# A change to a kernel

A Trainium2 kernel in Tile. Each change is traced through the code before it is run; then its result is given, and at the end why.

## The inputs

From the reference program:

~~~python
D_MODEL = 1024
BATCH = 1
SEQ = 128
DEPTH = 2
DEC_BATCH = 1
DEC_SEQ = 1024
PAST_LEN = 128
GRID_W = 64
D_MIX = D_MODEL
N_DIR = 2
RW_HEADS = 4
RW_HEAD = 64
RW_W = RW_HEADS * RW_HEAD
RW_DECAY_RANK = 64
RW_A_RANK = 64
RW_GATE_RANK = 128
RW_GN_EPS = 64e-5
RW_IN = 3 * RW_W + N_DIR * RW_DECAY_RANK + N_DIR * RW_A_RANK + RW_GATE_RANK
MLA_HEADS = 8
MLA_NOPE = 64
MLA_ROPE = 32
MLA_V = 64
MLA_Q_RANK = 256
MLA_KV_RANK = 128
MLA_W = MLA_HEADS * MLA_V
MLA_SCALE = (MLA_NOPE + MLA_ROPE) ** -0.5
ROPE_BASE = 10000.0
ROPE_AXIS_PAIRS = MLA_ROPE // 4
Q_BLOCK = 128
GM_GROUPS = 4
GM_GROUP_W = 64
GM_W = GM_GROUPS * GM_GROUP_W
CHUNK = 128
N_IN = RW_IN + MLA_Q_RANK + MLA_KV_RANK + MLA_ROPE + 2 * GM_W
D_FF = -(-8 * D_MODEL // (3 * 256)) * 256
ALPHA = (2 * DEPTH) ** 0.25
BETA = (8 * DEPTH) ** -0.25
F32 = jnp.float32
kernel_name = 'hybrid_rwkv7_mla_gmlp_diffusion_step'
~~~

The reference program's inputs, by name, type and shape:

~~~text
x_prompt: float32 [1, 128, 1024]
x_sample: float32 [1, 1024, 1024]
cache_ckv: float32 [1, 2, 128, 128]
cache_krope: float32 [1, 2, 128, 32]
state_rwkv: float32 [1, 2, 2, 4, 64, 64]
c: float32 [1, 1024]
c_ctx: float32 [1024]
ada_w: float32 [2, 1024, 6144]
ada_b: float32 [2, 6144]
w_in: float32 [2, 1024, 2080]
rw_conv: float32 [2, 3, 1152]
rw_w0: float32 [2, 2, 256]
rw_w2: float32 [2, 2, 64, 256]
rw_a0: float32 [2, 2, 256]
rw_a2: float32 [2, 2, 64, 256]
rw_g2: float32 [2, 128, 256]
rw_kk: float32 [2, 256]
rw_ka: float32 [2, 256]
rw_rk: float32 [2, 4, 64]
rw_gn_g: float32 [2, 256]
rw_gn_b: float32 [2, 256]
mla_q_norm: float32 [2, 256]
mla_q_up: float32 [2, 256, 768]
mla_kv_norm: float32 [2, 128]
mla_kv_up: float32 [2, 128, 1024]
gm_norm_g: float32 [2, 256]
gm_norm_b: float32 [2, 256]
gm_ws: float32 [2, 4, 128, 128]
gm_bs: float32 [2, 4, 128]
w_out: float32 [2, 1024, 1024]
ln1_g: float32 [2, 1024]
ln1_b: float32 [2, 1024]
ffn_w_in: float32 [2, 1024, 5632]
ffn_w_out: float32 [2, 2816, 1024]
ln2_g: float32 [2, 1024]
ln2_b: float32 [2, 1024]
~~~

## The kernel

This version passes the check below. Parts that the changes do not touch are left out, as marked.

~~~python
import math
from contextlib import ExitStack
import numpy as np
import concourse.bass as bass
import concourse.tile as tile
from concourse import mybir
F32 = mybir.dt.float32
F32R = mybir.dt.float32r
AF = mybir.ActivationFunctionType
ALU = mybir.AluOpType
AX = mybir.AxisListType
PSUM = bass.MemoryType.PSUM
DRAM = bass.MemoryType.DRAM
D = 1024
KD = D // 128
DEPTH = 2
T_LAT, T_CTX = 1024, 128
T = T_LAT + T_CTX
NT = T // 128
BLK = 384
NB = T // BLK
RW_IN = 1152
N_IN = 2080
D_FF = 2816
NF = D_FF // 128
ALPHA = (2 * DEPTH) ** 0.25
# ... lines 27 to 33 stand in the diff
_o = 0
for _n, _r in VECS:
    VOFF[_n] = _o
    _o += _r
NVEC = _o
# ... lines 39 to 43 left out
def host_constants():
# ... lines 45 to 61 left out
    cos = np.concatenate([cos, np.ones((T_CTX, 16), np.float32)], 0)
    sin = np.concatenate([sin, np.zeros((T_CTX, 16), np.float32)], 0)
    rq = np.stack([np.tile(cos.T, (8, 1)), np.tile(sin.T, (8, 1))], 1)
    rk = np.concatenate([cos, sin], 1).reshape(NT, 128, 32).transpose(1, 0, 2)
    return {"k_consts": out, "k_ropeq": np.ascontiguousarray(rq), "k_ropek": np.ascontiguousarray(rk)}
class Net:
    def __init__(self, ctx, tc, I, O, depth=DEPTH, dbg=None):
        self.ctx, self.tc, self.nc, self.I, self.O, self.depth, self.dbg = ctx, tc, tc.nc, I, O, depth, dbg
        self.uid = 0
        self.order = (0, 1, 2)
        self.flip = 0
    def pool(self, name, side=None, space=None, bufs=1):
# ... lines 74 to 76 left out
        if space is not None:
            kw["space"] = space
        st = ExitStack()
        p = st.enter_context(self.tc.tile_pool(**kw))
        return p, st.close
    def t(self, pool, shape, tag, dt=F32, bufs=None):
        self.uid += 1
        kw = dict(tag=tag, name=f"{tag}_{self.uid}")
        if bufs:
            kw["bufs"] = bufs
        return pool.tile(shape, dt, **kw)
    def psum(self, stream="ps"):
        b = self.banks[stream]
        b.append(b.pop(0))
        return self.t(self.ps, [128, 512], f"b{b[-1]}")
    def streams(self, **banks):
        self.banks = {k: [int(b) for b in x] for k, x in banks.items()}
    def mm3(self, out, terms):
        n = len(terms)
        mm = self.nc.tensor.matmul
        for i, (ah, al, bh, bl) in enumerate(terms):
# ... lines 98 to 111 left out
    def dump(self, name, ap):
        if self.dbg is not None and name in self.O:
            self.nc.sync.dma_start(self.O[name], ap)
    def setup(self):
        nc = self.nc
        self.const, c0 = self.pool("const")
        self.ps, c1 = self.pool("ps", space=PSUM)
        self.streams(ps="0123", bg="67", mp="45")
# ... lines 120 to 131 left out
        self.yd = d([128, 8, T], "yd")
# ... lines 133 to 136 left out
        self.vd = d([10, 128, 512], "vd")
        self.qd = d([8, 97, 2, T], "qd")
        self.kd = d([8, 64, 2, NK], "kd")
        self.krd = d([32, 2, NK], "krd")
        self.rkd = d([128, 4, T], "rkd")
# ... lines 142 to 157 left out
        self.xbd = [self.t(self.dram, [2, 2, 8, 4160], f"xbd{k}") for k in range(4)]
# ... lines 159 to 178 left out
    def ada(self, l, n, pool, tag="bg", ring=None, rows=1):
# ... lines 180 to 191 left out
        part = n // 2
        if part in (2, 5):
# ... lines 194 to 205 left out
        if part in (2, 5):
# ... lines 207 to 230 left out
    def to_h(self, i, rows, h, cols, tmp, bufs=2, halves=(0, 4), eng=None, act=False):
# ... lines 232 to 235 left out
        for k0 in halves:
            p = self.psum("bg")
            f = self.t(tmp, [128, 4, 128], "hf", bufs=bufs)
            for k in range(4):
                kk = k0 + k
                nc.tensor.transpose(p[:, 128 * k:128 * k + 128], rows[:, 128 * kk:128 * kk + 128], self.ident)
            for k in range(4):
                kk = k0 + k
# ... lines 244 to 251 left out
    def load(self, src, a, b, ring=None):
        r = self.raw(a * b, ring)
        v = r.rearrange("p (a b) -> p a b", a=a)
        for dst, s in src if isinstance(src, list) else [(slice(0, b), src)]:
            self.nc.sync.dma_start(v[:, :, dst], s)
        return r
    def split_w(self, r, a, tiles=None, eng=None, parts=1):
# ... lines 259 to 266 left out
        return self.split_w(self.load(src, a, b), a, eng=self.nc.vector if a == KD else None)
# ... lines 268 to 277 left out
    def project_a(self, l, tmp, ada=None, rows=None):
# ... lines 279 to 283 left out
        def part(b, ps, e):
            hh, hl = self.h[b]
            wh, wl = w[e]
            for j, p in enumerate(ps):
                s = slice(128 * j, 128 * j + 128)
                for k in range(4):
                    for n, (x, y) in enumerate(((hh, wh), (hh, wl), (hl, wh))):
                        nc.tensor.matmul(p, x[:, 4 * e + k, s], y[:, k], start=(e + k + n == 0), stop=(e == 1 and k == 3 and n == 2))
# ... lines 292 to 318 left out
    def project_cols(self, l, tmp, tmp2):
# ... lines 320 to 326 left out
        hv = self.t(tmp2, [128, 8], "rhv")
# ... lines 328 to 351 left out
        def values(ct, zc):
            for d in range(2):
                x = zc
                if d == 1:
                    x = self.t(tmp, [128, T], "kk", bufs=2)
                    nc.gpsimd.tensor_copy(x, zc[:, ::-1])
                o = self.t(tmp, [128, NT, 128], "kk", bufs=2)
                for i0 in range(0, NT, 3):
                    p = self.psum("bg")
                    for i in range(3):
                        nc.tensor.transpose(p[:, 128 * i:128 * i + 128], x[:, 128 * (i0 + i):128 * (i0 + i) + 128], self.ident)
                    self.copy(o[:, i0:i0 + 3].rearrange("p a b -> p (a b)"), p[:, 0:BLK])
                for half in range(2):
                    for h in range(2):
                        nc.scalar.dma_start(self.vtd[d, h, :, half::2, ct], o[64 * half:64 * half + 64, :, 64 * h:64 * h + 64])
        for mp in (2, 3, 1, 0, 4):
            n = 256 if mp < 4 else 128
            wh, wl = self.w_in_chunk(l, 256 * mp, n)
            for mi in range(n // 128):
# ... lines 371 to 403 left out
                if m in (2, 3):
                    kk = self.t(tmp, [128, T], "kk", bufs=2)
# ... lines 406 to 491 left out
    def mla_prep(self, l):
# ... lines 493 to 510 left out
        for i in range(NT):
# ... lines 512 to 531 left out
            co = ropek[:, i, 0:16].rearrange("p (o c) -> p o c", o=1).to_broadcast([128, 2, 16])
            si = ropek[:, i, 16:32].rearrange("p (o c) -> p o c", o=1).to_broadcast([128, 2, 16])
            k0, k1 = (kr[:, a].rearrange("p (a c) -> p a c", a=2) for a in range(2))
            nc.gpsimd.tensor_tensor(k0, x2, co, op=ALU.mult)
            nc.gpsimd.tensor_tensor(k1, x2, si, op=ALU.mult)
            nc.gpsimd.tensor_tensor(kr[:, 0, 0:16], kr[:, 0, 0:16], kr[:, 1, 16:32], op=ALU.subtract)
            nc.gpsimd.tensor_tensor(kr[:, 0, 16:32], kr[:, 0, 16:32], kr[:, 1, 0:16], op=ALU.add)
# ... lines 539 to 566 left out
        for pr in range(4):
            w = slice(128 * pr, 128 * pr + 128)
            for c0, n in ((0, 512), (512, 512), (1024, 256)):
# ... lines 570 to 574 left out
                for e in range(2):
                    nc.sync.dma_start(self.kd[2 * pr + e, :, :, s], o[64 * e:64 * e + 64].bitcast(F32))
        for g0 in range(0, 10, 2):
# ... lines 578 to 583 left out
            nc.sync.dma_start(self.vd[g0:g0 + 2].rearrange("g p n -> p g n"), o)
# ... lines 585 to 600 left out
        for b in range(NB):
# ... lines 602 to 608 left out
            for pr in range(4):
                p = up(wn, (slice(None), slice(2 * pr, 2 * pr + 2)), "p h n -> p (h n)")
                o = self.t(kp, [128, 2, BLK], "qo", F32R, bufs=2)
                self.split(o[:, 0], o[:, 1], p[:, 0:BLK])
                for e in range(2):
                    nc.sync.dma_start(self.qd[2 * pr + e, 0:64, :, bs], o[64 * e:64 * e + 64].bitcast(F32))
            for hg in range(2):
# ... lines 616 to 621 left out
                nc.gpsimd.tensor_tensor(f, f, g, op=ALU.add)
                o = self.t(kp, [128, 2, BLK], "qo", F32R, bufs=2)
                self.split(o[:, 0], o[:, 1], f, nc.gpsimd)
                for e in range(4):
                    nc.sync.dma_start(self.qd[4 * hg + e, 64:96, :, bs], o[32 * e:32 * e + 32].bitcast(F32))
        close_k()
        close_q()
    def mla(self, l, ap):
        nc = self.nc
        def load(h, q0, kT):
            lat = q0 < T_LAT
            nq = 512 if lat else 128
            nt = nq // 128
# ... lines 635 to 641 stand in the diff
            def score(p, i, k0, n):
                nc.tensor.matmul(p[:, 0:n], qT[0][:, 128 * i:128 * i + 128], kT[0][:, k0:k0 + n], start=True, stop=True)
            def wide(i, c):
                p = self.psum("as")
                score(p, i, 512 * c, 512)
                nc.vector.tensor_reduce(mx[:, i, c:c + 1], p, axis=AX.X, op=ALU.max)
            def narrow():
                p = self.psum("as")
                for i in range(nt):
                    score(p[:, 128 * i:], i, T if lat else T_LAT, 128)
                nc.vector.tensor_reduce(mx[:, 0:nt, 2] if lat else eye[:, m:m + 1], p[:, 0:nq].rearrange("p (i k) -> p i k", i=nt), axis=AX.X, op=ALU.max)
                if lat:
                    nc.vector.tensor_reduce(eye[:, m:m + nt], mx[:, 0:nt], axis=AX.X, op=ALU.max)
            def last():
                p = self.psum("as")
                for i in range(nt):
                    nc.tensor.matmul(p[0:97, 128 * i:128 * i + 128], eye[:, m + i - 96:m + i + 1], eye[:, 0:128], start=True, stop=True)
                nc.scalar.mul(qT[0][96:97, 0:nq], p[96:97, 0:nq], -1.0)
            steps = [lambda i=i, c=c: wide(i, c) for i in range(nt) for c in range(2)] if lat else []
            return qT, [*steps, narrow, last]
        def scores(kT, qT, kt_, nq, P):
            ks = slice(128 * kt_, 128 * kt_ + 128)
            p = self.psum("as")
            self.mm3(p[:, 0:nq], [(kT[0][:, ks], kT[1][:, ks], qT[0], qT[1])])
            nc.scalar.activation(P[:, 0:nq], p[:, 0:nq], AF.Exp, scale=MLA_SCALE)
        def finish(h, q0, nq, po, acc):
            w = min(nq, 256)
            parts = range(nq // w)
# ... lines 670 to 692 stand in the diff
        nc.vector.memset(ones, 1.0)
        q_tiles = {x: [self.t(ap, [NQR, 2, nq], f"qT{x}{i}", F32R) for i in range(n)] for x, nq, n in (("", 512, 3), ("c", 128, 2))}
        k_tiles = [self.t(ap, [NQR, 2, NK], f"kT{i}", F32R) for i in range(2)]
        for t in [*k_tiles, *q_tiles[""], *q_tiles["c"]]:
            nc.gpsimd.memset(t[96:128].bitcast(F32), 0.0)
        for t in k_tiles:
# ... lines 699 to 705 stand in the diff
                return []
# ... lines 707 to 731 stand in the diff
                    scores(kT, qT, k, 512, P)
                    if k:
                        nc.gpsimd.tensor_tensor(acc, Ps[0] if k == 1 else acc, P, op=ALU.add)
                    for f in todo[:1]:
                        f()
                    todo = todo[1:]
                ctx = blocks[n][0] if g == 4 and len(blocks[n]) > 1 else None
                if ctx:
                    accc = self.t(ap, [128, 128], "accc", bufs=2)
                    scores(kT, ctx[1], 8, 128, accc)
                for f in todo:
                    f()
                yield
                if before:
                    before()
                def products(h=h, q0=q0, vt=vt, acc=acc, po=po, Ps=Ps, kts=kts, ctx=ctx):
                    if not po:
                        po.append(self.psum("po"))
                    for k in kts:
                        for i in range(2):
# ... lines 752 to 771 stand in the diff
        nc.gpsimd.dma_start(g2, self.I["rw_g2"][l])
        hv = self.t(rp, [128, 4], "rhv")
        nc.vector.tensor_scalar(hv[:, 0:2], self.v(l, "rw_ka", 0, 2), -1.0, None, op0=ALU.mult)
        nc.vector.tensor_scalar(hv[:, 2:4], self.v(l, "rw_ka", 0, 2), -1.0, 1.0, op0=ALU.mult, op1=ALU.add)
# ... lines 776 to 778 left out
        Q = self.t(rp, [128, 8, 64], "Q")
        nc.gpsimd.memset(Q, 0.0)
        sl = self.t(rp, [64, 2, 4, 64], "so")
        for d in range(2):
            nc.gpsimd.dma_start(sl[:, d], self.I["state_rwkv"][0, l, d].rearrange("h v k -> v h k"))
        p = self.psum("rc")
        for ct in range(2):
            for d in range(2):
                nc.tensor.transpose(p[:, 64 * (2 * ct + d):64 * (2 * ct + d) + 64], sl[:, d, 2 * ct:2 * ct + 2].rearrange("p a b -> p (a b)"), self.ident[0:64, 0:64])
        S_lat = self.t(rp, [128, 2, 2, 64], "S", bufs=3)
        nc.vector.tensor_copy(S_lat.rearrange("p c u v -> p (c u v)"), p[:, 0:256])
        state = {True: None, False: S_lat}
# ... lines 791 to 861 stand in the diff
                    for ct in range(2):
# ... lines 863 to 923 stand in the diff
            for ct in range(2):
                for u in range(2):
                    for h in range(2):
                        nc.tensor.matmul(ps[h][:, 2 * ct + u], BK[u][rows[h], 2 * j + ct, bks[h]], AR[u][rows[h], 2 * j + ct], start=True, stop=True)
            for h in range(2):
                nc.vector.tensor_tensor(M1[:, h, 2 * j:2 * j + 2].rearrange("p c u t -> p (c u) t"), ps[h], self.mask.rearrange("p (o t) -> p o t", o=1).to_broadcast([128, 4, 128]), op=ALU.mult)
            yield
        ps = [self.psum("ra") for _ in range(2)]
        for cj in range(4):
            for u in range(2):
                for h in range(2):
                    o = 64 * (2 * cj + u)
# ... lines 936 to 942 stand in the diff
        full = lambda a: a[:, 0:4096].rearrange("j (s t) -> s j t", t=64)
# ... lines 944 to 971 stand in the diff
        L = lambda j, rg, g, c: M1[rg, 1 - g, j // 2, j % 2, c]
        half = lambda a, h: a.rearrange("p j (b h t) -> p j b h t", b=2, h=2)[:, :, :, h]
        jg = [(j, g) for j in range(8) for g in range(2)]
        def bank():
            return self.psum("ra")[:, 0:256].rearrange("p (j b t) -> p j b t", b=2, t=16)
        p = bank()
        for j, g in jg:
            nc.tensor.matmul(p[rows[g], j], L(j, rows[g], g, slice(0, 64)), half(xz[rows[g], 0], 0)[:, j], start=True, stop=True)
        m = half(self.q1.rearrange("p (o t) -> p o t", o=1), 0)
        nc.vector.tensor_tensor(half(Q, 0), p, m.to_broadcast([128, 8, 2, 16]), op=ALU.mult)
        yield
        p = self.psum("ra").rearrange("p (x j b t) -> p x j b t", x=2, b=2, t=16)
        for j, g in jg:
            nc.tensor.matmul(p[rows[g], 0, j], xz[rows[g], 1, j], half(Q[rows[g]], 0)[:, j], start=True, stop=True)
            nc.tensor.matmul(p[rows[g], 1, j], Q[rows[g], j], half(xz[rows[g], 1], 1)[:, j], start=True, stop=True)
        for x in range(2):
            nc.vector.tensor_tensor(half(xz[:, x], x), half(xz[:, x], x), p[:, x], op=ALU.add)
        yield
        A, B = ([slice(64 * g + o, 64 * g + o + 32) for g in range(2)] for o in (0, 32))
        q = self.psum("ra")[:, 0:256].rearrange("p (j t) -> p j t", t=32)
        for j, g in jg:
            nc.tensor.matmul(q[B[g], j], L(j, A[g], g, slice(32, 64)), xz[A[g], 0, j, 0:32], start=True, stop=True, tile_position=(64 * g, 64 * g + 32))
        Q2 = self.t(rp, [128, 8, 32], "Q2")
        nc.vector.tensor_copy(Q2[B[0]], q[B[0]])
        nc.scalar.copy(Q2[B[1]], q[B[1]])
        yield
        q = self.psum("ra")[:, 0:256].rearrange("p (j t) -> p j t", t=32)
        for j, g in jg:
# ... lines 1000 to 1006 stand in the diff
        rows = (slice(0, 64), slice(64, 128))
        oth = (slice(64, 128), slice(0, 64))
        gu = [(g, ct, u, rows[g]) for ct in range(2) for u in range(2) for g in range(2)]
        p4 = lambda p: p[:, 0:256].rearrange("p (c u t) -> p c u t", c=2, u=2)
        for j in range(2):
            S = state[is_ctx]
            p = p4(self.psum("rc"))
            for g, ct, u, rg in gu:
                h, ro, cj = 1 - g, oth[g], 2 * j + ct
                nc.tensor.matmul(p[rg, ct, u], M1[ro, h, cj, u, 0:64], UV[ro, h, u, cj, :], start=True, stop=(S is None))
                if S is not None:
                    nc.tensor.matmul(p[rg, ct, u], AR[u][ro, cj, 0:64], S[ro, ct, u, :], start=False, stop=True)
            R = self.t(rp, [128, 2, 2, 64], "R", bufs=2)
            nc.scalar.copy(R, p)
            yield
            p = p4(self.psum("rc"))
# ... lines 1023 to 1025 left out
            nc.scalar.copy(UV[0:64, 1, :, js].rearrange("p u c v -> p c u v"), p[0:64])
            nc.vector.tensor_copy(UV[64:128, 0, :, js].rearrange("p u c v -> p c u v"), p[64:128])
            yield
            p = self.psum("rc")
            ps_, po = (p[:, a:a + 256].rearrange("p (c u t) -> p c u t", c=2, u=2) for a in (0, 256))
            for h, ct, u, rg in gu:
                nc.tensor.matmul(ps_[rg, ct, u], BT[:, h, 2 * j + ct, u, :], UV[:, h, u, 2 * j + ct, :], start=True, stop=True, skip_group_check=True)
            for n, (h, ct, u, rg) in enumerate(gu):
                nc.tensor.matmul(po[rg, ct, u], UV[:, h, u, 2 * j + ct, :], M1[:, h, 2 * j + ct, u, 64:128], start=(n < 2 or S is None), stop=(S is None), skip_group_check=True)
            if S is not None:
                for h, ct, u, rg in gu:
                    nc.tensor.matmul(po[rg, ct, u], S[rg, ct, u, :], AR[u][rg, 2 * j + ct, 64:128], start=False, stop=True, skip_group_check=True)
            Sn = self.t(rp, [128, 2, 2, 64], "S", bufs=3)
            pc = EP[:, :, 2 * j:2 * j + 2].rearrange("p u (c o) -> p c u o", o=1).to_broadcast([128, 2, 2, 64])
            if S is not None:
                tmp = self.t(rp, [128, 2, 2, 64], "St")
                nc.vector.tensor_tensor(tmp, ps_, S, op=ALU.add)
# ... lines 1043 to 1045 left out
            state[is_ctx] = Sn
            tf = t0 + C * j
            tb = T - f0 - C * j - C
            yf, yb = (Y[:, a // 128, :, a % 128:a % 128 + C] for a in (tf, tb))
# ... lines 1050 to 1052 left out
            else:
                nc.vector.tensor_tensor(yf, yf, po[:, :, 0], op=ALU.add)
                nc.vector.tensor_tensor(yb, yb, po[:, :, 1, ::-1], op=ALU.add)
            if j == 0:
                yield
    def rw_post(self, l, b, rp, Y, g2, brk):
        nc = self.nc
        y = Y[:, b]
        s = slice(128 * b, 128 * b + 128)
        rk = self.t(rp, [128, 4, 128], "po_rk", bufs=2)
# ... lines 1063 to 1068 stand in the diff
            return self.t(rp, [128, 2, 128], tag, bufs=2)
        p = bank()
        nc.tensor.matmul(p, self.bones, y, start=True, stop=True)
        yc = tmp("po_y")
        nc.vector.scalar_tensor_tensor(yc, p, -1.0 / 64, y, op0=ALU.mult, op1=ALU.add)
        sq = tmp("po_t")
        nc.scalar.activation(sq, yc, AF.Square)
        yield
# ... lines 1077 to 1080 left out
        nc.vector.tensor_scalar(q, p[:, 0:4], 1.0 / 64, 64e-5, op0=ALU.mult, op1=ALU.add)
        self.rsqrt(q, q, 4)
        wide = tmp("po_t")
        nc.gpsimd.tensor_copy(wide.rearrange("p c (h o) -> p (c h) o", o=64), q.rearrange("p (c o) -> p c o", o=1).to_broadcast([128, 4, 64]))
        yield
# ... lines 1086 to 1088 left out
        nc.vector.tensor_tensor(yc, yc, p, op=ALU.mult)
        for ct in range(2):
            nc.vector.tensor_scalar(yc[:, ct], yc[:, ct], self.v(l, "rw_gn_g", ct), self.v(l, "rw_gn_b", ct), op0=ALU.mult, op1=ALU.add)
        yield
        p = bank()
        for ct in range(2):
            for d in range(2):
                nc.tensor.matmul(p[:, ct], brk[:, ct], rk[:, 2 * d + ct], start=(d == 0), stop=(d == 1))
        q = tmp("po_t")
        nc.vector.tensor_tensor(q, p, vg[:, 0:2], op=ALU.mult)
        nc.gpsimd.tensor_tensor(yc, yc, q, op=ALU.add)
        yield
        p = bank()
# ... lines 1102 to 1108 stand in the diff
        for x, n in enumerate("gb"):
            nc.gpsimd.dma_start(gb[:, x], self.I[f"{name}_{n}"][l:l + 1].to_broadcast([128, D]))
        if factor is not None:
            nc.gpsimd.tensor_scalar(gb, gb, factor, None, op0=ALU.mult)
        return gb
    def normalise(self, z, tmp, pieces=1):
        nc = self.nc
        st = self.t(tmp, [128, 2, 6], "lst", bufs=3)
        for h in range(2):
            nc.vector.bn_stats(st[:, h], z[:, 512 * h:512 * h + 512])
        mv = self.t(tmp, [128, 2], "lmv", bufs=3)
        nc.vector.bn_aggr(mv, st)
        rs = self.t(tmp, [128, 2], "lrs", bufs=3)
        nc.vector.tensor_scalar(rs[:, 0:1], mv[:, 1:2], 1e-5, None, op0=ALU.add)
        self.rsqrt(rs[:, 0:1], rs[:, 0:1], 1)
        nc.vector.scalar_tensor_tensor(rs[:, 1:2], mv[:, 0:1], -1.0, rs[:, 0:1], op0=ALU.mult, op1=ALU.mult)
        for n in range(pieces):
            w = slice(D * n // pieces, D * (n + 1) // pieces)
            nc.scalar.activation(z[:, w], z[:, w], AF.Identity, scale=rs[:, 0:1], bias=rs[:, 1:2])
    def load_y(self, l, y, k, ring, a=0, e=T):
        r = self.raw(e - a, ring)
        self.nc.scalar.dma_start(r, self.yd[:, k, a:e])
        for b, (hh, hl) in sorted(y.items()):
# ... lines 1132 to 1135 left out
    def w_out(self, l, lnp, y, ws, gate, cols, wp):
# ... lines 1137 to 1140 left out
        x1 = self.t(self.dram, [NT, 128, D], "x1", bufs=1)
        self.h2 = {}
        zs = {}
        def product(i, ns):
            if i == 8:
                gates.append(self.gate(l, 0, 1, lnp))
            if i not in zs:
                zs[i] = self.t(zp, [128, D], "z", bufs=3) if i % 4 else self.t(wp, [128, D], "z0")
            hh, hl = y[i // 3]
            s = slice(128 * (i % 3), 128 * (i % 3) + 128)
            for n in ns:
# ... lines 1152 to 1155 left out
                nc.vector.tensor_tensor(zs[i][:, w], p[:, 0:256], gates[-1][:, w], op=ALU.mult)
        def finish(i):
            if i % 3 == 0:
                self.h2[i // 3] = self.hy()
            z = zs[i]
            x = self.t(lnp, [128, D], "xres")
            if l == 0:
                nc.scalar.dma_start(x, self.x_tile(i))
                nc.vector.scalar_tensor_tensor(z, x, ALPHA, z, op0=ALU.mult, op1=ALU.add)
            else:
                nc.scalar.dma_start(x, self.x[i])
                nc.vector.tensor_tensor(x, x, gp[:, 0], op=ALU.mult)
                nc.vector.tensor_tensor(x, x, gp[:, 1], op=ALU.add)
                nc.vector.tensor_tensor(z, z, x, op=ALU.add)
            self.normalise(z, lnp)
            self.to_h(i, z, self.h2[i // 3], cols, lnp, eng=nc.vector, act=True)
            (nc.vector if i > 6 else nc.gpsimd).tensor_tensor(z, z, gb[:, 0], op=ALU.mult)
            (nc.vector if i > 6 else nc.gpsimd).tensor_tensor(z, z, gb[:, 1], op=ALU.add)
# ... lines 1174 to 1184 left out
    def ffn_chunk(self, l, f):
        w = self.I["ffn_w_in"][l]
        src = [(slice(128 * g, 128 * g + 128), w[:, g * D_FF + 128 * f:g * D_FF + 128 * f + 128].rearrange("(k p) n -> p k n", p=128)) for g in range(2)]
        return self.load(src, KD, 256)
    def ffn(self, l, lnp, extra, first):
        nc = self.nc
        accp, close_acc = self.pool("acc", "right")
        acc = [self.t(accp, [128, D], "acc", bufs=NT) for _ in range(NT)]
# ... lines 1193 to 1195 left out
        def chunk_in(f):
# ... lines 1197 to 1201 left out
            hid[f] = (*h, self.split_w(self.ffn_chunk(l, f), KD) if f else first())
        def chunk_out(f):
            return self.load_split(w_out[128 * f:128 * f + 256].rearrange("(k p) n -> p k n", p=128), 2, D)
# ... lines 1205 to 1237 left out
        for f in range(0, NF, 2):
# ... lines 1239 to 1244 left out
            else:
                chunk_in(f)
                for b in self.order:
# ... lines 1248 to 1253 left out
                for b in self.order:
# ... lines 1255 to 1257 left out
        last = l == self.depth - 1
        if last:
# ... lines 1260 to 1262 left out
        x2 = None if last else self.t(self.dram, [NT, 128, D], "x2")
        self.h = []
        for i in range(NT):
            if i == 8:
                gate = self.gate(l, 1, 1, lnp)
            z = acc[i]
            s = slice(128 * i, 128 * i + 128)
            for h in range(2):
# ... lines 1271 to 1275 left out
                (nc.vector if last and i > 6 else nc.gpsimd).tensor_tensor(z[:, w], z[:, w], g, op=ALU.add)
            if last:
                pieces = 4 if i == NT - 1 else 1
                self.normalise(z, lnp, pieces)
                for n in range(pieces):
                    w = slice(D * n // pieces, D * (n + 1) // pieces)
                    (nc.vector if i > 6 and n % 2 == 0 else nc.gpsimd).tensor_tensor(z[:, w], z[:, w], gb[:, 0, w], op=ALU.mult)
                    (nc.gpsimd if n % 2 else nc.vector).tensor_tensor(z[:, w], z[:, w], gb[:, 1, w], op=ALU.add)
                    (nc.sync if n % 2 else nc.scalar).dma_start(self.O["o_sample"][0, 128 * i:128 * i + 128] if i < 8 else self.O["o_prompt"][0, :, w], z[:, w])
            else:
                self.normalise(z, lnp)
            if last:
                pass
            else:
                nc.scalar.dma_start(x2[i], z)
                if i % 3 == 0:
                    self.h.append(self.hy())
# ... lines 1293 to 1301 left out
    def run(self):
# ... lines 1303 to 1309 left out
        self.h = [self.hy() for _ in range(NB)]
# ... lines 1311 to 1314 left out
        def rows(g, e):
            tiles = [3 * b + j for b in g for j in range(3)]
            if e == 0:
                for i in tiles:
                    xs[i] = self.t(xp, [128, D], "x", bufs=6)
# ... lines 1320 to 1322 left out
        for l in range(self.depth):
# ... lines 1324 to 1341 left out
            close_c()
            close_gc()
            for c in self.span:
                c()
            rp, close_r = self.pool("rw", "left")
# ... lines 1347 to 1355 stand in the diff
            wp, close_w = self.pool("wo", "left")
            rp, close_r = self.pool("wr", "left")
            self.flop = 0
            ws, raw = {}, {}
# ... lines 1360 to 1362 left out
            def load_w(n):
                raw[n] = self.load(self.I["w_out"][l, :, 256 * n:256 * n + 256].rearrange("(k p) n -> p k n", p=128), KD, 256, ring())
                if n < 3:
                    ws[n] = self.split_w(raw[n], KD, [self.t(wp, [128, 2048], f"wo{x}", F32R) for x in range(2)] if n == 2 else None, nc.vector)
            row = lambda k, *part: lambda: self.load_y(l, y, k, ring(), *part)
            loads = [row(6), row(7), lambda: load_w(0), row(0), row(1), lambda: load_w(1), lambda: load_w(2)]
# ... lines 1369 to 1371 left out
            for _ in other:
# ... lines 1373 to 1375 left out
                ready = self.written // 4
                if ready > seen:
                    loads += [row(k) for k in range(2 + seen, 2 + ready)]
                    seen = ready
                if self.written == 15 and ready == 3:
                    loads += [row(5, 0, 512)]
                    self.written = seen = 16
            loads += [lambda: load_w(3), row(5, 512, T)]
            for f in loads:
                f()
            order.close()
            self.dump("d_y", self.yd)
# ... lines 1388 to 1396 left out
            def first():
# ... lines 1398 to 1405 left out
            def extra(i):
                if i == 0 and nl < self.depth:
                    self.load_vecs(nl, self.adp)
                for a in todo[:2 if len(todo) > 10 - i else 1]:
                    self.ada(*a, self.adp, ring=(lnp, 1, "fx"))
                    todo.pop(0)
            self.ffn(l, lnp, extra, first)
# ... lines 1413 to 1415 left out
def build(tc, I, O, depth=DEPTH, dbg=None):
    with ExitStack() as ctx:
        Net(ctx, tc, I, O, depth, dbg).run()
# ... lines 1419 to 1422 left out
_OUTS = {"o_prompt": (1, T_CTX, D), "o_sample": (1, T_LAT, D), "o_ckv": (1, DEPTH, T_CTX, 128), "o_krope": (1, DEPTH, T_CTX, 32),
         "o_state": (1, DEPTH, 2, 4, 64, 64)}
def kernel(**inputs):
    import concourse.bacc as _bacc
    from concourse.bass_utils import run_bass_kernel_spmd as _run
    nc = _bacc.Bacc("TRN2", target_bir_lowering=False, num_devices=1)
    arrays, I, O = {}, {}, {}
# ... lines 1430 to 1433 left out
    for name, a in arrays.items():
        I[name[3:-5]] = nc.dram_tensor(name, a.shape, mybir.dt.from_np(a.dtype), kind="ExternalInput").ap()
    for name, shape in _OUTS.items():
        O[name] = nc.dram_tensor(f"{name}_dram", shape, F32, kind="ExternalOutput").ap()
    with tile.TileContext(nc, schedule_with_timeline_sim=True) as tc:
        build(tc, I, O)
    r = _run(nc, [arrays], core_ids=[0])
    return tuple(r.results[0][f"{n}_dram"] for n in _OUTS)
~~~

## The check

Each version is built for the chip and then run in the instruction-level simulator with its race detector on. The run must end, and the outputs must be finite and agree with the reference within bounds. A version can fail by a data race, a semaphore race, a deadlock, NaN or inf, wrong values, a read of memory that it has not written, or a refusal by the build. The simulator fills memory that was never written with NaN and refuses most reads of bytes that still belong to an earlier tile. Tile gives a tile its slot at its first write; tiles of one tag take their slots in the order in which the code first writes them, while other ready work may be reordered; a deadlock over slots is found when the kernel is built.

## Change 1, to the kernel above

~~~diff
--- before.py
+++ after.py
@@ -27,7 +27,6 @@
 LAM = math.exp(-0.5)
 MLA_SCALE = 96 ** -0.5
 C = 64
-RW_PACE = 1.08
 VECS = [("ln1_g", 8), ("ln1_b", 8), ("ln2_g", 8), ("ln2_b", 8), ("rw_conv", 27), ("rw_w0", 4), ("rw_a0", 4),
         ("rw_kk", 2), ("rw_ka", 2), ("rw_rk", 2), ("rw_gn_g", 2), ("rw_gn_b", 2), ("mla_q_norm", 2), ("mla_kv_norm", 1)]
 VOFF = {}
@@ -635,7 +634,7 @@
             x_ = "" if lat else "c"
             t = q_tiles[x_].pop(0)
             q_tiles[x_].append(t)
-            nc.sync.dma_start(t[0:97].bitcast(F32), self.qd[h, :, :, q0:q0 + nq])
+            nc.scalar.dma_start(t[0:97].bitcast(F32), self.qd[h, :, :, q0:q0 + nq])
             qT = t[:, 0], t[:, 1]
             mx = self.t(ap, [128, 4, 3], "mx" + x_, bufs=3)
             m = 128 if lat else 132
@@ -670,23 +669,24 @@
             r = slice(0, 64 * len(parts))
             o = self.t(ap, [128, 256], "o", bufs=2)
             nc.scalar.copy(o[r, 0:w], po[r, 0:w])
-            def normalise():
-                p = self.psum("as")
-                for i in parts:
-                    nc.tensor.matmul(p[64 * i:64 * i + 64, 0:w], ones, acc[:, w * i:w * i + w], start=True, stop=True)
-                rc = self.t(ap, [128, 256], "rc")
-                nc.vector.reciprocal(rc[r, 0:w], p[r, 0:w])
-                nc.gpsimd.tensor_tensor(o[r, 0:w], rc[r, 0:w], o[r, 0:w], op=ALU.mult)
-                c = slice(64 * (h % 2), 64 * (h % 2) + 64)
-                for i in parts:
-                    nc.scalar.dma_start(self.yd[c, 2 + h // 2, q0 + w * i:q0 + w * i + w], o[64 * i:64 * i + 64, 0:w])
-            return normalise
+            yield
+            p = self.psum("as")
+            for i in parts:
+                nc.tensor.matmul(p[64 * i:64 * i + 64, 0:w], ones, acc[:, w * i:w * i + w], start=True, stop=True)
+            rc = self.t(ap, [128, 256], "rc")
+            nc.vector.reciprocal(rc[r, 0:w], p[r, 0:w])
+            nc.gpsimd.tensor_tensor(o[r, 0:w], rc[r, 0:w], o[r, 0:w], op=ALU.mult)
+            yield
+            c = slice(64 * (h % 2), 64 * (h % 2) + 64)
+            for i in parts:
+                nc.scalar.dma_start(self.yd[c, 2 + h // 2, q0 + w * i:q0 + w * i + w], o[64 * i:64 * i + 64, 0:w])
         def head(h):
-            vt = self.t(ap, [128, 10, 64], "vt", bufs=2)
-            nc.sync.dma_start(vt, self.vd[:, :, 64 * h:64 * h + 64].rearrange("g p n -> p g n"))
             kT = k_tiles[h % 2]
-            nc.sync.dma_start(kT[0:64].bitcast(F32), self.kd[h])
-            return (kT[:, 0], kT[:, 1]), vt
+            nc.scalar.dma_start(kT[0:64].bitcast(F32), self.kd[h])
+            return kT[:, 0], kT[:, 1]
+        def values(h):
+            vts[h] = self.t(ap, [128, 10, 64], "vt", bufs=2)
+            nc.scalar.dma_start(vts[h], self.vd[:, :, 64 * h:64 * h + 64].rearrange("g p n -> p g n"))
         eye = self.t(ap, [128, 133], "eye", F32R)
         nc.vector.tensor_copy(eye[:, 0:128], self.ident)
         ones = self.t(ap, [128, 64], "ones")
@@ -699,7 +699,7 @@
             nc.vector.memset(t[96:97, 0].bitcast(F32), 1.0)
             nc.sync.dma_start(t[64:96].bitcast(F32), self.krd)
         units = [(h, q) for h in range(8) for q in ([0], [T_LAT, 512])]
-        heads, blocks, late = {}, [], []
+        heads, vts, blocks, late = {}, {}, [], []
         self.written = 0
         def prepare(n):
             if n >= len(units):
@@ -707,25 +707,28 @@
             h, qs = units[n]
             if h not in heads:
                 heads[h] = head(h)
-            blocks.append([(q0, *load(h, q0, heads[h][0])) for q0 in qs])
+            blocks.append([(q0, *load(h, q0, heads[h])) for q0 in qs])
             *w, narrow, last = blocks[n][-1][2]
-            steps = [[], [w[0], w[1]], [w[2], w[3]], [w[4], w[5]], [w[6], w[7], narrow], [last]]
+            steps = [w[0:2], w[2:4], w[4:6], [w[6], w[7], narrow], [last]]
             for g, f in enumerate(blocks[n][0][2] if len(qs) > 1 else []):
-                steps[1 + 2 * g].append(f)
+                steps[g + 1].append(f)
             return steps
         for n in range(2):
             for x in prepare(n):
                 for f in x:
                     f()
+        values(0)
         yield
-        before, carry = None, []
+        before, carry = None, [[], []]
         for n, (h, _) in enumerate(units):
-            steps = [carry, *prepare(n + 2)[1:]]
-            kT, vt = heads[h]
+            steps = [*carry, *prepare(n + 2)]
+            kT, vt = heads[h], vts[h]
             q0, qT, _ = blocks[n][-1]
             acc = self.t(ap, [128, 512], "acc", bufs=2)
             po, Ps = [], {}
             for g, kts in enumerate(([0, 1], [2, 3], [4, 5], [6, 7], [9])):
+                if g == 1 and n % 2 == 0 and h < 7:
+                    values(h + 1)
                 todo = steps[g] if g < len(steps) else []
                 for k in kts:
                     P = Ps[k] = self.t(ap, [128, 512], "P", bufs=4)
@@ -752,20 +755,24 @@
                             nc.tensor.matmul(po[0][64 * i:64 * i + 64, 0:256], vt[:, k], Ps[k][:, 256 * i:256 * i + 256], start=(k == 0), stop=(k == 9))
                     if kts[-1] == 9:
                         late.append(finish(h, q0, 512, po[0], acc))
+                        next(late[-1])
                     if ctx:
                         pc = self.psum("as")
                         nc.tensor.matmul(pc[0:64, 0:128], vt[:, 8], accc[:, 0:128], start=True, stop=True)
                         late.append(finish(h, ctx[0], 128, pc, accc))
+                        next(late[-1])
                 before = products
-                if late and g > 1:
-                    late.pop(0)()
+                for f in late[:g]:
+                    next(f, None)
                 if g == 3:
                     self.written = n
+                    late.clear()
                 yield
-            carry = steps[5] if len(steps) > 5 else []
+            carry = steps[5:7] or [[], []]
         before()
         for f in late:
-            f()
+            for _ in range(2):
+                next(f, None)
     def rwkv(self, l, rp, other):
         nc = self.nc
         g2 = self.t(rp, [128, 256], "rg2")
@@ -791,71 +798,33 @@
         Y = self.t(rp, [128, NT, 2, 128], "Y")
         segs = [(T_LAT, 0, True)] + [(128 * i, T_CTX + 128 * i, False) for i in range(8)]
         n = len(segs)
-        ready, xz, prep, double, post = {}, {}, {}, {}, []
-        def start(i):
-            if i < n:
-                prep[i] = self.rw_prep(segs[i], rp, hv)
-                ready[i] = next(prep[i])
-        def go(stream, i):
-            if i in stream:
-                next(stream[i], None)
-        solves = {}
-        def solve(i):
-            if i < n:
-                solves[i] = self.rw_solve(rp, ready[i][3], self.xbd[i % 4])
-        def row():
-            for i in sorted(solves):
-                x = next(solves[i])
-                if x is not None:
-                    xz[i] = x
-                    double[i] = self.rw_double(rp, ready[i][3], x, Q)
-                    del solves[i]
-                return
-        def solved(i):
-            while i in solves:
-                row()
-        pace = [0.0]
-        def slot(*work, first=()):
-            pace[0] += RW_PACE - 1
-            if pace[0] >= 1:
-                pace[0] -= 1
-                next(other, None)
-                next(other, None)
+        kept = [{} for _ in segs]
+        flow = [self.rw_operands(segs[i], rp, hv, Q, self.xbd[i % 4], kept[i]) for i in range(n)]
+        def turn(g):
+            return lambda: next(g, None)
+        def slot(first, work):
             next(other, None)
-            for f, *a in first:
-                f(*a)
-            for _ in range(3):
-                row()
+            for f in first:
+                f()
             next(other, None)
-            for f, *a in work:
-                f(*a)
+            for f in work:
+                f()
+        next(flow[0])
         next(other)
-        start(0)
-        slot((go, prep, 0))
-        slot((go, prep, 0), (solve, 0), (start, 1))
-        slot((go, prep, 0))
-        slot((go, prep, 1))
-        slot((go, prep, 1), (solve, 1))
-        slot((go, prep, 1))
-        slot((solved, 0), (go, double, 0))
-        for _ in range(3):
-            slot((go, double, 0))
-        for i in range(n):
-            scan = self.rw_scan(segs[i], rp, Y, state, xz[i], *ready[i])
-            j = i + 2
-            def turn():
-                next(scan, None)
+        post = []
+        for i in range(-2, n):
+            scan = self.rw_scan(segs[i], rp, Y, state, **kept[i]) if i >= 0 else iter(())
             posts = [self.rw_post(l, b, rp, Y, g2, brk) for b in post]
             post = []
-            def posting():
-                for p in posts:
-                    next(p, None)
-            slot((turn,), (start, j))
-            slot((turn,), (go, prep, j), first=[(posting,)])
-            slot((turn,), (go, prep, j), (solve, j), first=[(solved, i + 1), (go, double, i + 1), (posting,)])
-            slot((turn,), (go, prep, j), first=[(go, double, i + 1), (posting,)])
-            slot((turn,), first=[(go, double, i + 1), (posting,)])
-            slot((turn,), first=[(go, double, i + 1), (posting,)])
+            for k in range(6):
+                first, work = [turn(p) for p in posts], [turn(scan)]
+                if 0 <= i + 2 < n:
+                    work.append(turn(flow[i + 2]))
+                if 0 <= i + 1 < n:
+                    (first if k > 1 else work).append(turn(flow[i + 1]))
+                if k == 5 and i + 3 < n:
+                    work.append(turn(flow[i + 3]))
+                slot(first, work)
             if i == 0:
                 p = self.psum("rc")
                 for d in range(2):
@@ -863,61 +832,65 @@
                         nc.tensor.transpose(p[0:64, 128 * (2 * d + ct):128 * (2 * d + ct) + 128], state[True][:, ct, d, :], self.ident)
                 so = self.t(rp, [64, 512], "so")
                 nc.vector.tensor_copy(so, p[0:64])
-                nc.scalar.dma_start(self.O["o_state"][0, l].rearrange("d h v k -> v (d h) k"), so.rearrange("p (a k) -> p a k", k=64))
+                nc.sync.dma_start(self.O["o_state"][0, l].rearrange("d h v k -> v (d h) k"), so.rearrange("p (a k) -> p a k", k=64))
                 post.append(8)
             if i >= 5:
                 post += [8 - i, i - 1]
-            ready.pop(i), xz.pop(i)
         posts = [self.rw_post(l, b, rp, Y, g2, brk) for b in post]
-        for _ in range(5):
-            slot(*((next, p, None) for p in posts))
-    def rw_prep(self, seg, rp, hv):
+        for _ in range(6):
+            slot([], [turn(p) for p in posts])
+    def rw_operands(self, seg, rp, hv, Q, xd, kept):
         nc = self.nc
         t0, f0, is_ctx = seg
         n = 128
         rows = (slice(0, 64), slice(64, 128))
         ch = lambda a: a.rearrange("p c (j t) -> p c j t", t=C)
         cc = lambda a: a.rearrange("p (j c) t -> p c j t", j=2)
-        AR, BK = {}, {}
-        EP = self.t(rp, [128, 2, 4], "EP", bufs=4)
         UV = self.t(rp, [128, 2, 2, 4, 64], "UV", bufs=4)
-        M1 = self.t(rp, [128, 2, 4, 2, 128], "M1", bufs=3)
-        BT = self.t(rp, [128, 2, 4, 2, 64], "BT", bufs=3)
+        zs, stores = [], []
         for d in range(2):
             lo = t0 if d == 0 else T - f0 - n
             tn, fn = slice(lo, lo + n), slice(t0, t0 + n) if d == 0 else slice(f0, f0 + n)
-            rev = (lambda a: a) if d == 0 else (lambda a: a[..., ::-1])
             z = self.t(rp, [128, 6, 128], "zin", bufs=2)
             nc.sync.dma_start(z, self.zd[:, 0:6, tn])
             sz = self.t(rp, [128, 4, 128], "szin", bufs=2)
             nc.sync.dma_start(sz, self.sd[:, d, :, fn])
             for h in range(2):
                 nc.sync.dma_start(UV[rows[h], h, d], self.vtd[d, h, :, fn.start // C:fn.start // C + 2].rearrange("p j c v -> p (j c) v"))
+            zs.append((tn, z, sz))
+        yield
+        AR, BK = {}, {}
+        EP = self.t(rp, [128, 2, 4], "EP", bufs=4)
+        M1 = self.t(rp, [128, 2, 4, 2, 128], "M1", bufs=3)
+        BT = self.t(rp, [128, 2, 4, 2, 64], "BT", bufs=3)
+        for d, (tn, z, sz) in enumerate(zs):
+            rev = (lambda a: a) if d == 0 else (lambda a: a[..., ::-1])
             r, k, kk = (rev(z[:, i:i + 4:3]) for i in range(3))
             cu, ta = sz[:, 0:2], sz[:, 2:4]
             pb = self.t(rp, [128, 4, C + 1], f"PB{d}")
             nc.gpsimd.memset(pb[:, :, 0:1], 1.0)
             nc.scalar.activation(cc(pb[:, :, 1:]), ch(cu), AF.Exp, scale=-LAM)
             nc.gpsimd.tensor_copy(EP[:, d], pb[:, :, C])
-            ip = self.t(rp, [128, 2, 128], "pr_i")
+            ip = self.t(rp, [128, 2, 128], "pr_i", bufs=2)
             nc.scalar.activation(ip, cu, AF.Exp, scale=LAM)
-            kd = self.t(rp, [128, 2, 128], "pr_k")
+            kd = self.t(rp, [128, 2, 128], "pr_k", bufs=2)
             for ct in range(2):
                 nc.scalar.activation(kd[:, ct], ta[:, ct], AF.Identity, scale=hv[:, ct:ct + 1], bias=hv[:, 2 + ct:3 + ct])
-            nc.vector.tensor_tensor(kd, kd, k, op=ALU.mult)
             ar = self.t(rp, [128, 4, 128], f"AR{d}", bufs=4)
             bk = self.t(rp, [128, 4, 192], f"BK{d}")
             AR[d], BK[d] = ar, bk
             nc.gpsimd.tensor_tensor(cc(ar[:, :, 0:64]), ch(kk), cc(pb[:, :, 0:64]), op=ALU.mult)
             nc.vector.tensor_tensor(cc(ar[:, :, 64:128]), ch(r), cc(pb[:, :, 1:]), op=ALU.mult)
+            nc.vector.tensor_tensor(kd, kd, k, op=ALU.mult)
             nc.vector.tensor_tensor(cc(bk[0:64, :, 0:64]), ch(kd[0:64]), ch(ip[0:64]), op=ALU.mult)
+            nc.gpsimd.tensor_tensor(ta, ta, kk, op=ALU.mult)
             nc.gpsimd.tensor_tensor(cc(bk[64:128, :, 128:192]), ch(kd[64:128]), ch(ip[64:128]), op=ALU.mult)
-            nc.gpsimd.tensor_tensor(ta, ta, kk, op=ALU.mult)
             nc.vector.tensor_tensor(cc(bk[:, :, 64:128]), ch(ta), ch(ip), op=ALU.mult)
-            rk = self.t(rp, [128, 2, 128], "pr_r")
+            rk = self.t(rp, [128, 2, 128], "pr_r", bufs=2)
             nc.gpsimd.tensor_tensor(rev(rk), kd, r, op=ALU.mult)
-            nc.scalar.dma_start(self.rkd[:, 2 * d:2 * d + 2, tn], rk)
-        yield AR, EP, UV, M1, BT
+            stores.append((self.rkd[:, 2 * d:2 * d + 2, tn], rk))
+        kept.update(AR=AR, EP=EP, UV=UV, M1=M1, BT=BT)
+        yield
         bks = (slice(0, 128), slice(64, 192))
         for j in range(2):
             ps = [self.psum("ra").rearrange("p (c t) -> p c t", t=128) for _ in range(2)]
@@ -936,7 +909,11 @@
                     nc.tensor.transpose(ps[h][:, o:o + 64], BK[u][rows[h], cj, bks[h]], self.ident[rows[h], rows[h]])
         for h in range(2):
             nc.scalar.copy(BT[:, h].rearrange("p c u k -> p (c u k)"), ps[h])
-    def rw_solve(self, rp, M1, xd):
+        for a, b in stores:
+            nc.sync.dma_start(a, b)
+        yield from self.rw_solve(rp, M1, xd, kept)
+        yield from self.rw_double(rp, M1, kept["xz"], Q)
+    def rw_solve(self, rp, M1, xd, kept):
         nc = self.nc
         rows = (slice(0, 64), slice(64, 128))
         diag = lambda a: a.rearrange("g j (b r) -> (g j b) r", b=4)[:, 0:1024].rearrange("q (s t) -> q s t", t=64)[:, :, 0:16]
@@ -944,28 +921,47 @@
         ltd = self.t(self.dram, [2, 8, 4160], "ltd", bufs=2)
         for g in range(2):
             nc.sync.dma_start(full(ltd[g]), M1[rows[g], 1 - g, :, :, 0:64].rearrange("p c u t -> p (c u) t"))
+        yield
         Db = self.t(rp, [64, 16, 16], "Db", bufs=2)
         nc.sync.dma_start(Db, diag(ltd))
-        Xb = self.t(rp, [64, 2, 16, 16], "Xb")
-        X = Xb[:, 0]
+        yield
+        Xb = self.t(rp, [64, 2, 256], "Xb")
+        X, D = Xb[:, 0], Db.rearrange("p a b -> p (a b)")
+        def at(a, o, *dims):
+            return bass.AP(a.tensor, a.offset + o, [a.ap[0], *([x, y] for x, y in dims)])
         nc.gpsimd.memset(X, 0.0)
-        nc.gpsimd.memset(X.rearrange("p a b -> p (a b)")[:, 0:256:17], 1.0)
-        nc.vector.tensor_copy(X[:, 1, 0:1], Db[:, 0, 1:2])
-        for t_ in range(2, 16):
-            pr = self.t(rp, [64, 240], "pr_x", bufs=2)
-            pp = pr[:, 0:t_ * t_].rearrange("p (j s) -> p j s", s=t_)
-            Lr = Db[:, 0:t_, t_].rearrange("p (o s) -> p o s", o=1).to_broadcast([64, t_, t_])
-            nc.vector.tensor_tensor(pp, X[:, 0:t_, 0:t_].rearrange("p s j -> p j s"), Lr, op=ALU.mult)
-            nc.vector.tensor_reduce(X[:, t_, 0:t_], pp, axis=AX.X, op=ALU.add)
-            yield
-        nc.vector.tensor_copy(Xb[:, 1], X.rearrange("p a b -> p b a"))
-        xz = self.t(rp, [128, 2, 8, 64], "xz", bufs=3)
-        for x in range(2):
-            nc.sync.dma_start(diag(xd[x]), Xb[:, x])
+        nc.gpsimd.memset(X[:, 0:256:17], 1.0)
+        nc.vector.tensor_copy(at(X, 16, (34, 8)), at(D, 1, (34, 8)))
+        for s in (2, 4, 8):
+            b = 8 // s
+            q = self.t(rp, [64, 64], "Xq")
+            for x in range(2):
+                pr = self.t(rp, [64, 512], "pr_x")
+                if x == 0:
+                    l, m = (D, s, 34 * s, 1, 0, 16), (X, 0, 34 * s, 0, 1, 16)
+                    o = q[:, 0:s * s * b]
+                else:
+                    l, m = (X, 17 * s, 34 * s, 16, 0, 1), (q, 0, s * s, 0, 1, s)
+                    o = at(X, 16 * s, (34 * s, b), (16, s), (1, s))
+                def part(a, o, sb, si, sj, sk):
+                    if s == 2:
+                        return [at(a, o + j * sj, (sb, b), (si, s), (sk, s)) for j in range(s)]
+                    return [at(a, o + i * sb, (si, s), (sj, s), (sk, s)) for i in range(b)]
+                for p_, l_, m_ in zip(part(pr, 0, s ** 3, s * s, s, 1), part(*l), part(*m)):
+                    nc.vector.tensor_tensor(p_, l_, m_, op=ALU.mult)
+                nc.vector.tensor_reduce(o, pr[:, 0:s ** 3 * b].rearrange("p (a k) -> p a k", k=s), axis=AX.X, op=ALU.add)
+            if s == 4:
+                yield
+        Xs, Xt = (Xb[:, x].rearrange("p (a b) -> p a b", a=16) for x in range(2))
+        nc.vector.tensor_copy(Xt, Xs.rearrange("p a b -> p b a"))
+        for x, y in enumerate((Xs, Xt)):
+            nc.sync.dma_start(diag(xd[x]), y)
+        yield
+        xz = kept["xz"] = self.t(rp, [128, 2, 8, 64], "xz", bufs=3)
         for x in range(2):
             for g in range(2):
                 nc.sync.dma_start(xz[rows[g], x], full(xd[x, g]))
-        yield xz
+        yield
     def rw_double(self, rp, M1, xz, Q):
         nc = self.nc
         rows = (slice(0, 64), slice(64, 128))
@@ -1000,7 +996,7 @@
             nc.tensor.matmul(q[A[g], j], Q2[B[g], j], xz[B[g], 1, j, 32:64], start=True, stop=True, tile_position=(64 * g + 32, 64 * g))
         nc.vector.tensor_copy(xz[A[0], 1, :, 32:64], q[A[0]])
         nc.scalar.copy(xz[A[1], 1, :, 32:64], q[A[1]])
-    def rw_scan(self, seg, rp, Y, state, xz, AR, EP, UV, M1, BT):
+    def rw_scan(self, seg, rp, Y, state, AR, EP, UV, M1, BT, xz):
         nc = self.nc
         t0, f0, is_ctx = seg
         X2 = xz[:, 1].rearrange("p (c u) t -> p c u t", u=2)
@@ -1063,6 +1059,7 @@
         vg = self.t(rp, [128, 3, 128], "po_v", bufs=2)
         nc.sync.dma_start(rk, self.rkd[:, :, s])
         nc.sync.dma_start(vg, self.zd[:, 6:9, s])
+        yield
         def bank():
             return self.psum("ra")[:, 0:256].rearrange("p (c t) -> p c t", c=2)
         def tmp(tag):
@@ -1102,7 +1099,7 @@
         for ct in range(2):
             nc.tensor.matmul(p[:, ct], g2[:, 128 * ct:128 * ct + 128], vg[:, 2], start=True, stop=True)
         nc.vector.tensor_tensor(yc, yc, p, op=ALU.mult)
-        nc.scalar.dma_start(self.yd[:, 0:2, s], yc)
+        nc.sync.dma_start(self.yd[:, 0:2, s], yc)
     def ln_rows(self, l, name, pool, factor=None, tag="lngb", bufs=None):
         nc = self.nc
         gb = self.t(pool, [128, 2, D], tag, bufs=bufs)
@@ -1347,9 +1344,11 @@
             self.streams(**{"as": "0127", "po": "3", "ra": "45", "rc": "6"})
             ap, close_m = self.pool("at", "right")
             other = self.mla(l, ap)
+            E = mybir.EngineType
+            with self.tc.manual_schedule(engines={E.PE, E.DVE, E.Activation, E.Pool, E.SP}):
+                self.rwkv(l, rp, other)
             order = ExitStack()
-            order.enter_context(self.tc.manual_schedule(engines={mybir.EngineType.PE}))
-            self.rwkv(l, rp, other)
+            order.enter_context(self.tc.manual_schedule(engines={E.PE}))
             close_r()
             self.open_span()
             y = {b: self.hy() for b in self.order}
~~~

### Trace

1. The diff, in order.
 - `RW_PACE` goes; it was read only in the old `slot`.
 - `load`, `head`: DMAs of `qT`, `kT` move from `nc.sync` to `nc.scalar`; `vt` moves to `values(h)` and dict `vts`.
 - `finish` becomes a three-piece generator (tags `o`, `rc`; banks `as`, `po`).
 - `prepare` returns five step groups; `carry` holds two.
 - `rwkv` has a new driver; `rw_prep` becomes `rw_operands`, which chains `rw_solve` and `rw_double`; `pr_i`, `pr_k`, `pr_r` get two slots.
 - `rw_solve` uses block doubling (`Xb`, `Xq`, `pr_x`) with hand-built access patterns.
 - `rw_scan` takes keywords; `rw_post` gains a yield; three stores (`o_state`, `rkd`, `yd`) move to sync.
 - `run`: `manual_schedule` over five engines around `rwkv`.

2. Attention steps. `steps = [*carry, *prepare(n + 2)]` with `carry = [[], []]` has 2 + 5 = 7 groups. Unit 0 runs groups 0..4, that is the two empty ones and s0, s1, s2 of unit 2; `steps[5:7]` carries s3 (`w[6], w[7], narrow`) and s4 (`last`). Unit 1 runs them at g = 0 and 1. So unit 2's row 96 is ready before unit 2 scores. Middle trip, n = 7: unit 9's context narrow joins s1 and its last joins s2, both within unit 7. End: n = 14 has `prepare(16) = []`, steps is the carry alone, and `steps[5:7]` is empty, giving two empty lists. The `eye` columns: lat writes 128..131, context writes 132. The context `last` reads columns 36..132, and columns 128..131 were written by unit 0. Closed.

3. Rotating q and k tiles. Three lat q tiles: unit n+2 takes the tile of unit n−1, whose scores were all emitted before unit n starts. The two context tiles alternate between odd units. `k_tiles[h % 2]` is reloaded for head h at unit 2h−2, after units 2h−4 and 2h−3 scored. These are held tiles, so the accesses are plain dependencies on earlier instructions.

4. Could `vt` (2 slots) block? `values(h + 1)` runs at unit 2h, g = 1. Head h−1's tile is last read by the g = 4 products of unit 2h−1, which `before()` issues at unit 2h, g = 0. The read precedes the write. `vts[h]` is set one head earlier, and `values(0)` precedes the first yield, so the name exists too.

5. `finish`. Odd unit n leaves two entries at unit n+1, g = 0, each advanced once (copy of `po` or `pc` to `o`, two slots). `late[:g]`: g = 1 gives entry 0 its second piece; g = 2 gives entry 0 its store and entry 1 its second piece; g = 3 stores entry 1, then `self.written = n` and `late.clear()`. `rc` has one slot and each multiply reads it before the next reciprocal. After unit 15, `before()` adds two and `range(2)` finishes each. Bank 3 is copied out before unit n+1's g = 0 products open it again at g = 1. No store is lost.

6. Pieces of a flow. Yields give P1 loads, P2 operands, P3 and P4 the two `j`, P5 BT, stores and `ltd`, P6 `Db`, P7 s = 2 and 4, P8 s = 8 and `xd` stores, P9 `xz`, P10..P13 doubling: 13 pieces. Flow m takes P1 at i = m−3, k = 5 (flow 0 before the loop), P2..P7 at i = m−2, P8..P13 at i = m−1. Flow 0: i = −2 then i = −1, so `**kept[0]` at i = 0 has AR, EP, UV, M1, BT and xz. Flow 8: P1 at i = 5, P13 at i = 7. The count 1 + 6 + 6 agrees.

7. All five engines now follow code order, so a slot needed before its old tile's last reader is emitted could be a deadlock, where that reader waits, directly or not, for work behind the instruction that needs the slot. Tag by tag:
 - `zin`, `szin` (2): read through P2 at k = 0, rewritten at k = 5.
 - `UV` (4): at i = m, k = 5 the tiles m..m+3 are at most four, and the scan's sixth piece is emitted first.
 - `AR`, `EP` (4): three live. `M1`, `BT` (3): first written at P3 and P5, m..m+2 live; m+3 begins at i = m+1, after scan m ended.
 - `BK`, one slot: written P2, last read P5, before the next P2. `pr_r` (2): stored at P5.
 - `Xb`, one slot: P7 at k = 5, stored at the next k = 0, rewritten at the next k = 5. `Db` and `ltd` (2) are ample; `xz` (3) has two live.
 - Banks 4, 5: printed users empty the bank before yielding; bank 6 likewise in the printed scan pieces.
 The scan has six pieces and six turns. Every printed release precedes its claimant.

8. Posts. The five visible yields give six pieces, and six slots run them. Two posts hold two `po_rk`, `po_v`, `po_y`; the next pair starts after k = 5. For i = 5 the posts are blocks 3 and 4; segment 5 has t0 = 512 (block 4) and reversed lo = 384 (block 3), already stored by P5. Parts of the post body are left out, but the old five slots matched the old pieces.

9. Block doubling: are the indices right? `Db[s, t]` holds L[t, s] at 16s + t. The base copy puts 34b + 1 into 34b + 16, that is X[2b+1, 2b]. For s = 4, block 1 starts at row 8: D offset 4 + 136 + i + 16k is row 8+k, column 12+i, giving L[12+i, 8+k]; X offset 136 + 16k + j is X[8+k, 8+j]. Second product: 68 + 136 = 204 is X[12, 12]; output 64 + 136 = 200 is X[12, 8]. X21 = X22·L21·X11, the recurrence's solution. At s = 8, `pr` needs 8³ = 512 of 512, `q` 64 of 64. Zeros and diagonal are set first by memsets, so no unwritten X is read.

10. Legality of those operands. The multiplies have three free dims, as other vector multiplies here have, all starting at partition 0, one quadrant. The second `tensor_reduce` writes [64, b, s, s] from [64, a, k]: counts agree (s = 2: 16, s = 4: 32, s = 8: 64), though the rank differs. Whether the builder compares rank is not shown. The Trainium skill page on SBUF says partitions come from dim 0 alone; `a.ap[0]` is kept and offsets stay under 256 elements, inside the row.

11. Moved DMAs. The Trainium skill's DMA page says two DMAs on one engine are not ordered, so the DRAM round trips (`ltd`, `xd`, `rkd`, `yd`) rest on Tile's waits; they are pool tiles, which Tile tracks. Space grows by 3 × 1 KiB for `pr_*`, plus about 0.4 KiB; the total cannot be formed.

12. The remainder of `other` (161 yields, against 1 + 2·72 = 145 calls) runs after `close_r` under PE order only, with its own pool `at` still open. `E.PE` ordering is entered again before it.

13. Weighing: no printed line fails. The riskiest new access is the s = 8 reduction into `at(X, 16 * s, ...)`, where index arithmetic holds and only a rank check could refuse it; slot order under the five-engine schedule closes by the turn order in step 7. The forecast is a pass, with some doubt left for the build.

Verdict before the run: it passes the check (chance of passing: 77 in 100).

### Result

The version passed the check.

## Why change 1 passed

A near version deadlocked:

~~~text
DeadlockException: Deadlock detected!
Tile vt_718_4336 (needed by I-4337, InstDMACopy from kernel.py::685) is waiting for a slot of tag 'vt' of pool 'at' (bufs=2); all of that tag's slots are held by vt_562_3714, vt_588_3803.
Tile b0_727_4361 (needed by I-4362, InstMatmult from kernel.py::642) is waiting for a slot of tag 'b0' of pool 'ps' (bufs=1); all of that tag's slots are held by b0_722_4343.
If the tiles on a line above must be live at the same time, raise bufs= for their tag or give some of them another tag.
  line 1429, in kernel: with tile.TileContext(nc, schedule_with_timeline_sim=True) as tc:
~~~

From that version to this one (the hunks that bear on the fault; 3 others are left out):

~~~diff
--- before.py
+++ after.py
@@ -682,9 +682,10 @@
                 nc.scalar.dma_start(self.yd[c, 2 + h // 2, q0 + w * i:q0 + w * i + w], o[64 * i:64 * i + 64, 0:w])
         def head(h):
-            vt = self.t(ap, [128, 10, 64], "vt", bufs=2)
-            nc.scalar.dma_start(vt, self.vd[:, :, 64 * h:64 * h + 64].rearrange("g p n -> p g n"))
             kT = k_tiles[h % 2]
             nc.scalar.dma_start(kT[0:64].bitcast(F32), self.kd[h])
-            return (kT[:, 0], kT[:, 1]), vt
+            return kT[:, 0], kT[:, 1]
+        def values(h):
+            vts[h] = self.t(ap, [128, 10, 64], "vt", bufs=2)
+            nc.scalar.dma_start(vts[h], self.vd[:, :, 64 * h:64 * h + 64].rearrange("g p n -> p g n"))
         eye = self.t(ap, [128, 133], "eye", F32R)
         nc.vector.tensor_copy(eye[:, 0:128], self.ident)
@@ -717,13 +718,16 @@
                 for f in x:
                     f()
+        values(0)
         yield
         before, carry = None, [[], []]
         for n, (h, _) in enumerate(units):
             steps = [*carry, *prepare(n + 2)]
-            kT, vt = heads[h]
+            kT, vt = heads[h], vts[h]
             q0, qT, _ = blocks[n][-1]
             acc = self.t(ap, [128, 512], "acc", bufs=2)
             po, Ps = [], {}
             for g, kts in enumerate(([0, 1], [2, 3], [4, 5], [6, 7], [9])):
+                if g == 1 and n % 2 == 0 and h < 7:
+                    values(h + 1)
                 todo = steps[g] if g < len(steps) else []
                 for k in kts:
~~~

The easiest place to break is the two-slot tag `vt`. With `manual_schedule` over five engines, Activation keeps code order, so a `vt` load that comes before the last read of the tile it displaces closes a cycle if that read waits, directly or not, for Activation work behind the load.

That read is `products` at g = 4 of a head's second unit, deferred through `before` into the next unit's g = 0, after its scores. `if g == 1 and n % 2 == 0 and h < 7:` with `values(h + 1)` puts the load behind `before()`. At n = 2, head 2's tile claims head 0's slot after unit 1's products are emitted.

The near version loaded `vt` in `head(h)`, called by `prepare(n + 2)` as the unit opens. At n = 2 the message shows vt_718 waiting on vt_562 and vt_588: heads 0 and 1. Counting tiles, vt_718, mx, acc and P precede b0_722, the scores of k = 0, so its Exp very likely sits behind the blocked load on Activation. b0_727 is `narrow`, which waits for that bank on PE, ahead of the products that free head 0. The cycle closes; the message does not name the reader.

The kernel before the change also loaded `vt` in `head`, but through `nc.sync`, with only PE order fixed. The deciding rule, slot at first write plus fixed engine order, comes from the check's text and the code. The near version gave no program, so no chip is involved.

The trace in hindsight. The forecast was right. Step 4 decided it: it put the g = 4 products at unit 2h, g = 0, before `values(h + 1)` at g = 1. It did not say that Activation's fixed order can make the opposite order a cycle. Step 10 is false in "offsets stay under 256 elements": `pr` is [64, 512], and at s = 8 the multiply reaches element 511, still inside its row. The pass settles step 10's rank doubt for the build. Step 8 rested partly on left-out lines of the post body, and step 11 could not form the space total; the build fitted.

To carry over. When a manual schedule fixes more engines' order, check for every tile tag that the instruction claiming a slot comes, in code order, after the deferred last reader of the tile it displaces, following bank waits between engines as well.
